# A change to a kernel

A Trainium2 kernel in raw Bass. Each change is traced through the code before it is run; then its result is given, and at the end why.

## The inputs

From the reference program:

~~~python
D_MODEL = 1024
BATCH = 1
SEQ = 256
DEPTH = 2
DEC_BATCH = 1
DEC_SEQ = 32
PAST_LEN = 512
CHUNK = 64
MIX_WIDTH = D_MODEL
C_CONV = MIX_WIDTH // 2
CONV_WIDTH = 31
N_HEADS = 8
HEAD_DIM = (MIX_WIDTH - C_CONV) // N_HEADS
ATT_WIDTH = N_HEADS * HEAD_DIM
N_IDX_HEADS = 8
IDX_DIM = 64
MAX_TOPK = 256
Q_BLOCK = 128
D_FF = 2816
ROPE_THETA = 10000.0
EPS = 1e-6
ATT_SCALE = HEAD_DIM ** -0.5
IDX_SCALE = IDX_DIM ** -0.5
IDX_HEAD_SCALE = N_IDX_HEADS ** -0.5
IN_COLS = 2 * C_CONV + 3 * ATT_WIDTH + N_IDX_HEADS * IDX_DIM + IDX_DIM + N_IDX_HEADS
kernel_name = 'hymba_conformer_dsa_stream_step'
_drawn_inputs = setup_inputs
def setup_inputs(seed: int = 0) -> dict:
    key = jax.random.key(seed)
    ks = jax.random.split(key, 24)
    f32 = jnp.float32
    def nrm(k, shape, scale):
        return jax.random.normal(k, shape, f32) * scale
    def gain(k, shape):
        return 1.0 + 0.02 * jax.random.normal(k, shape, f32)
    return {
        'x_prompt': nrm(ks[0], (BATCH, SEQ, D_MODEL), 1.0),
        'x_sample': nrm(ks[1], (DEC_BATCH, DEC_SEQ, D_MODEL), 1.0),
        'cache_k': nrm(ks[2], (DEPTH, DEC_BATCH, PAST_LEN, N_HEADS, HEAD_DIM), 1.0),
        'cache_v': nrm(ks[3], (DEPTH, DEC_BATCH, PAST_LEN, N_HEADS, HEAD_DIM), 1.0),
        'cache_kidx': nrm(ks[4], (DEPTH, DEC_BATCH, PAST_LEN, IDX_DIM), 1.0),
        'state_conv': nrm(ks[5], (DEPTH, DEC_BATCH, CONV_WIDTH - 1, C_CONV), 0.5),
        'ffn1_norm_pre': gain(ks[6], (DEPTH, D_MODEL)),
        'ffn1_norm_post': gain(ks[7], (DEPTH, D_MODEL)),
        'ffn1_w_up': nrm(ks[8], (DEPTH, D_MODEL, 2 * D_FF), D_MODEL ** -0.5),
        'ffn1_w_down': nrm(ks[9], (DEPTH, D_FF, D_MODEL), D_FF ** -0.5),
        'mix_norm_pre': gain(ks[10], (DEPTH, D_MODEL)),
        'mix_norm_post': gain(ks[11], (DEPTH, D_MODEL)),
        'w_in': nrm(ks[12], (DEPTH, D_MODEL, IN_COLS), D_MODEL ** -0.5),
        'conv_w': nrm(ks[13], (DEPTH, CONV_WIDTH, C_CONV), CONV_WIDTH ** -0.5),
        'conv_b': nrm(ks[14], (DEPTH, C_CONV), 0.02),
        'conv_ln_g': gain(ks[15], (DEPTH, C_CONV)),
        'conv_ln_b': nrm(ks[16], (DEPTH, C_CONV), 0.02),
        'w_out': nrm(ks[17], (DEPTH, MIX_WIDTH, D_MODEL), MIX_WIDTH ** -0.5),
        'ffn2_norm_pre': gain(ks[18], (DEPTH, D_MODEL)),
        'ffn2_norm_post': gain(ks[19], (DEPTH, D_MODEL)),
        'ffn2_w_up': nrm(ks[20], (DEPTH, D_MODEL, 2 * D_FF), D_MODEL ** -0.5),
        'ffn2_w_down': nrm(ks[21], (DEPTH, D_FF, D_MODEL), D_FF ** -0.5),
    }
def setup_inputs(seed=0):
    import zlib
    import numpy as np
    out = dict(_drawn_inputs(seed))
    spreads = {}
    factors = {'ffn2_norm_pre': 3.009, 'ffn2_norm_post': 3.907}
    for name, (base, spread) in spreads.items():
        noise = np.random.default_rng([zlib.crc32(name.encode()), seed]).standard_normal(out[name].shape)
        drawn = base * np.exp(spread * noise) if base else spread * noise
        out[name] = __import__('jax').numpy.asarray(drawn.astype(out[name].dtype))
    for name, factor in factors.items():
        out[name] = (out[name] * factor).astype(out[name].dtype)
    return out
~~~

## The kernel

This version passes the check below. Parts that the changes do not touch are left out, as marked.

~~~python
from contextlib import ExitStack
import numpy as np
import concourse.bass as bass
from concourse import mybir
F32 = mybir.dt.float32
F32R = mybir.dt.float32r
ALU = mybir.AluOpType
ACT = mybir.ActivationFunctionType
AX_X = mybir.AxisListType.X
P = 128
D = 1024
SEQ = 256
DEC = 32
T = SEQ + DEC
PAST = 512
SKEYS = PAST + DEC
DEPTH = 2
DFF = 2816
KD = D // P
KF = DFF // P
CC = 512
CT = CC // P
TAPS = 31
HIST = TAPS - 1
HEADS = 8
HD = 64
# ... lines 27 to 35 left out
TOK = [(0, 128), (128, 128), (256, 32)]
# ... lines 37 to 39 left out
WIDX = 2 * HD + HEADS
EXT = HIST + SEQ + HIST + DEC
CO = EXT - HIST
# ... lines 43 to 50 stand in the diff
    return (f // 2) * U_LAYER + (f % 2) * (U_UP + U_DOWN + U_IN + U_OUT)
def mix_unit(m):
    return m * U_LAYER + U_UP + U_DOWN
def gain(n, l, c):
    return (n * DEPTH + l) * KD + c
def cvec(n, l, ct):
    return 6 * DEPTH * KD + (n * DEPTH + l) * CT + ct
def build(nc, ins, consts, outs):
    (y_prompt, y_sample, prompt_k, prompt_v, prompt_ki, prompt_conv,
     sample_k, sample_v, sample_ki, sample_conv) = outs
    with ExitStack() as ctx:
# ... lines 62 to 64 left out
        at = [0]
        def sb(name, shape, dt=F32):
            size = int(np.prod(shape[1:])) * 4
            t = nc.alloc_sbuf_tensor_at(name, list(shape), dt, offset=BASE + at[0])
            at[0] += (size + 31) // 32 * 32
            assert at[0] <= SIZE - 64, (name, at[0])
            return t
        def sem(name):
            return ctx.enter_context(nc.semaphore(name))
# ... lines 74 to 77 left out
        hh = sb("hh", [P, KD, T], F32R)
        hl = sb("hl", [P, KD, T], F32R)
        y = sb("y", [P, KD * T])
        cinv = sb("cinv", [P, CO])
        accx = sb("accx", [P, T])
        sq = sb("sq", [P, 2, T])
        ysq = sb("ysq", [P, 2 * T])
        acc = sb("acc", [P, T])
        root = sb("root", [P, T])
# ... lines 87 to 92 stand in the diff
        ghi = sb("ghi", [P, KF * T], F32R)
        glo = sb("glo", [P, KF * T], F32R)
        g_end = at[0]
        proj_at = at[0]
        proj = sb("proj", [P, 24 * T])
        ident = sb("ident", [P, P])
        ones = sb("ones", [P, P])
# ... lines 100 to 102 left out
        par = sb("par", [P, 120])
        taps = sb("taps", [P, DEPTH * CT * TAPS])
        ext = sb("ext", [P, CT, EXT])
        kiT = sb("kiT", [P, T])
# ... lines 107 to 115 left out
        stat = sb("stat", [P, 10 * 8])
        statein = sb("statein", [HIST, CC])
# ... lines 118 to 129 stand in the diff
        ropb = sb("ropb", [P, T])
        kc_at = at[0]
# ... lines 132 to 134 left out
        kirow = sb("kirow", [P, 3, HD])
        assert at[0] <= g_end, at[0] - g_end
        at[0] = g_at
        kTs = sb("kTs", [P, 4, SKEYS])
# ... lines 139 to 146 stand in the diff
        yc = sb("yc", [P, CT, CO])
        crow = sb("crow", [HIST, 2, CC])
        assert at[0] <= proj_at + Q * T * 4
        at[0] = g_at
        xrow = sb("xrow", [P, 3, D])
        prow = sb("prow", [120, P])
        trow = sb("trow", [TAPS, DEPTH * CC])
        ps = ctx.enter_context(nc.psum_tensor("ps", [P, 8 * 512], F32))
        def bank(b, rows=slice(0, P), lo=0, n=T):
            return ps[rows, 512 * b + lo:512 * b + lo + n]
# ... lines 157 to 165 left out
        w_used = sem("w_used")
        x_ready = sem("x_ready")
# ... lines 168 to 172 left out
        hh_ready = sem("hh_ready")
        hl_ready = sem("hl_ready")
# ... lines 175 to 179 left out
        glo_ready = sem("glo_ready")
        ysq_ready = sem("ysq_ready")
        y_saved = sem("y_saved")
        acc_ready = sem("acc_ready")
        ss_done = sem("ss_done")
        proj_saved = sem("proj_saved")
        tail_in = sem("tail_in")
        tail_hi = sem("tail_hi")
        tail_lo = sem("tail_lo")
# ... lines 189 to 210 left out
        u_ready = sem("u_ready")
        st_T = sem("st_T")
        st_ready = sem("st_ready")
# ... lines 214 to 219 stand in the diff
        csq_used = sem("csq_used")
        croot_ready = sem("croot_ready")
# ... lines 222 to 227 left out
        krow_T = sem("krow_T")
# ... lines 229 to 235 left out
        pv_done = sem("pv_done")
# ... lines 237 to 242 left out
        act_chain = sem("act_chain")
# ... lines 244 to 249 left out
        def _(sp):
# ... lines 251 to 259 left out
            def down_step(f, i):
                w = w_of[f % 2][1]
                u = ffn_unit(f) + U_UP
                for r in range(6):
                    d, part = divmod(r, 3)
                    load(r % 2, u + 12 * i + 2 * r - 2,
                         strip_view(w, f // 2, part * 8 * P, PARTS[part] * P, (2 * i + d) * STRIP), PARTS[part])
            def in_step(m, i, c0):
                u = mix_unit(m)
                load(0, u + 4 * i - 2, strip_view("w_in", m, 0, D, c0))
                load(1, u + 4 * i, strip_view("w_in", m, 0, D, c0 + STRIP))
# ... lines 271 to 295 left out
        def _(act):
            n_chain = [0]
            def link(ins_):
                n_chain[0] += 1
                ins_.then_inc(act_chain, 1)
                act.wait_ge(act_chain, n_chain[0])
            def split_hi(unit, raw_slot, split_slot, half, raw_count, n=8, old=True):
                act.wait_ge(loaded[raw_slot], 16 * raw_count)
                if old:
                    act.wait_ge(w_used, unit - 3)
                act.activation(whi[:, split_slot, 0:n, :], raw[:, raw_slot, 0:n, half * P:(half + 1) * P],
                               ACT.Copy).then_inc(hi_ready, 1)
            def split_quad(u0, i, rel, down_raw=None, old=True):
                q, half = divmod(rel, 2)
                split_hi(u0 + 4 * i + rel, q, rel, half, u0 // 4 + i + 1, 8, old)
            def split_x(s, hq, g):
                for c in range(KD):
                    act.wait_ge(x_ready, 8 * s + c + 1)
                    act.activation(hh[:, c, :], x[:, c, :], ACT.Copy, scale=par[:, g + c:g + c + 1]).then_inc(hh_ready, 1)
# ... lines 315 to 317 left out
            def pre_root(s):
                act.wait_ge(sx_done, s + 1)
                act.activation(root[:], bank(6), ACT.Sqrt, bias=epsc[:, 0:1], scale=1.0 / D).then_inc(root_ready, 1)
            def post_root(s, half_step):
                k = 4.0 if half_step else 1.0
                act.wait_ge(ss_done, s + 1)
                act.activation(root[:], bank(6), ACT.Sqrt, bias=epsc[:, 1:2] if half_step else epsc[:, 0:1],
# ... lines 325 to 331 stand in the diff
                link(act.activation(stat[:, 79:80], epsc[:, 0:1], ACT.Sqrt))
# ... lines 333 to 349 stand in the diff
                sqrt_table()
                ud = u + U_UP
                def ahead(i, j, last):
                    jj = j + 4
                    if jj < 12:
                        r, half = divmod(jj, 2)
                        split_hi(ud + 12 * i + jj, r % 2, jj % 4, half, ud // 4 + 3 * i + r // 2 + 1, PARTS[r % 3])
                    elif not last:
                        r, half = divmod(jj - 12, 2)
                        split_hi(ud + 12 * i + jj, r % 2, jj % 4, half, ud // 4 + 3 * i + 3 + r // 2 + 1, 8)
# ... lines 360 to 368 stand in the diff
                else:
                    down_step(0, False)
                    down_step(1, True)
                post_root(s, True)
            def mixer(m, s):
                u = mix_unit(m)
                act.wait_ge(tail_in, 48 * (m + 1))
                act.activation(wthi[:], wtail[:], ACT.Copy).then_inc(tail_hi, 1)
                def in_step(i, first):
                    for j in range(4):
# ... lines 379 to 386 stand in the diff
                act.activation(wiT[:], bank(5, slice(0, HEADS)), ACT.Copy).then_inc(tail_saved, 1)
                act.wait_ge(kidx_T, m + 1)
                act.activation(kiTs[:, 0:PAST], bank(5, n=PAST), ACT.Copy).then_inc(kiTs_ready, 1)
                for hp in range(4):
                    act.wait_ge(kcT_done, 4 * m + hp + 1)
                    act.activation(kTs[:, hp, 0:PAST], bank(hp, n=PAST), ACT.Copy).then_inc(kTs_ready, 1)
                act.wait_ge(rope_done, 13 * m + 5)
                act.activation(kiTs[:, PAST:SKEYS], kiT[:, SEQ:T], ACT.Copy).then_inc(kiTs_ready, 1)
                for g in range(2):
                    act.wait_ge(lgS_done, 2 * m + g + 1)
                    act.activation(relS[:, g, :], bank(2 * g, n=SKEYS), ACT.Relu, scale=HD ** -0.5).then_inc(relS_ready, 1)
                for h in range(HEADS):
# ... lines 399 to 401 left out
                    act.activation(relP[:, h % 2, :], bank(6 + h % 2, n=384), ACT.Relu,
                                   scale=HD ** -0.5).then_inc(rel_ready, 1)
                with act.Fori(1, 4) as i:
                    in_step(i, False)
                act.wait_ge(st_T, m + 1)
                act.activation(ext[:, :, HIST + SEQ:HIST + SEQ + HIST],
# ... lines 408 to 415 stand in the diff
                                   scale=rtok[0:n, tt:tt + 1]).then_inc(vrow_ready, 1)
                for hp in range(4):
                    act.wait_ge(rope_done, 13 * m + 5 + 4 + hp + 1)
                    act.activation(kTs[:, hp, PAST:SKEYS], proj[:, (K + hp) * T + SEQ:(K + hp + 1) * T],
                                   ACT.Copy).then_inc(kTs_ready, 1)
                def softmax_exp(n):
                    act.wait_ge(max_ready, 10 * m + n + 1)
                    spans = [(0, SKEYS)] if n < 2 else [(0, P), (P, 384)]
                    for j, (a, b) in enumerate(spans):
                        last = act.activation(prob[:, n % 2, a:b], prob[:, n % 2, a:b], ACT.Exp,
                                              bias=stat[:, 8 * n + 2 + j:8 * n + 3 + j],
                                              accum_out=stat[:, 8 * n + 4 + j:8 * n + 5 + j])
                    last.then_inc(exp_ready, 1)
                def save_pT(n):
# ... lines 430 to 432 left out
                    if n < 2:
                        act.activation(probT[:, n % 2, 0:512], bank(4, n=512), ACT.Copy)
                        act.activation(probT[0:DEC, n % 2, 512:640], bank(5, slice(0, DEC), n=P),
                                       ACT.Copy).then_inc(pT_ready, 1)
                    else:
                        act.activation(probT[:, n % 2, 0:384], bank(4 + n % 2, n=384), ACT.Copy).then_inc(pT_ready, 1)
                def save_att(n):
                    if n == 1:
                        act.wait_ge(pv_done, 10 * m + 2)
                        act.activation(y[:, 4 * T:8 * T].rearrange("p (c t) -> p c t", c=4)[:, :, SEQ:T],
                                       bank(7, n=P).rearrange("p (c t) -> p c t", c=4), ACT.Copy).then_inc(att_saved, 1)
                    elif n % 2:
                        hp = (n - 2) // 2
# ... lines 446 to 456 stand in the diff
                        for ct in range(CT):
                            act.wait_ge(dev_ready, 4 * m + ct + 1)
                            if ct >= 2:
                                act.wait_ge(csq_used, 4 * m + ct - 1)
                            act.activation(y[:, (ct % 2) * CO:(ct % 2 + 1) * CO], yc[:, ct, :],
                                           ACT.Square).then_inc(csq_ready, 1)
                    if n == 8:
                        act.wait_ge(csq_used, 4 * m + 4)
                        act.activation(cinv[:], bank(3, n=CO), ACT.Sqrt, bias=epsc[:, 0:1],
                                       scale=1.0 / CC).then_inc(croot_ready, 1)
                save_att(9)
                for ct in range(CT):
                    act.wait_ge(cn_ready, 4 * m + ct + 1)
                    for src, dst, n in ((0, 0, SEQ), (SAMPLE_AT, SEQ, DEC)):
                        last = act.activation(y[:, ct * T + dst:ct * T + dst + n], yc[:, ct, src:src + n], ACT.Silu,
                                              bias=par[:, cvec(2, m, ct):cvec(2, m, ct) + 1],
                                              scale=par[:, cvec(1, m, ct):cvec(1, m, ct) + 1])
                    link(last)
                    act.activation(hh[:, ct, :], y[:, ct * T:(ct + 1) * T], ACT.Copy).then_inc(hh_ready, 1)
                sqrt_table()
                for g in range(2):
                    act.wait_ge(crow_T, 2 * m + g + 1)
                    act.activation(crow[:, g, :], bank(2 * g + 1, slice(0, HIST), n=CC), ACT.Copy).then_inc(crow_ready, 1)
                for tt, b in enumerate((0, 2, 1)):
                    n = TOK[tt][1]
                    act.wait_ge(krow_T, 4 * m + tt + 1)
                    act.activation(krow[0:n, tt, :], bank(b, slice(0, n), n=CC), ACT.Copy).then_inc(krow_ready, 1)
                act.wait_ge(krow_T, 4 * m + 4)
                for tt, (t0, n) in enumerate(TOK):
                    last = act.activation(kirow[0:n, tt, :], bank(3, slice(0, n), HD * tt, HD), ACT.Copy)
                last.then_inc(krow_ready, 1)
# ... lines 488 to 495 stand in the diff
            for name, dst in (("ident", ident), ("swap", swap), ("cosT", cosT), ("sinT", sinT), ("stack", stack)):
                act.dma_start(dst[:], consts[name]).then_inc(const_in, 16)
            for n, name in enumerate(("ffn1_norm_pre", "ffn1_norm_post", "mix_norm_pre", "mix_norm_post",
                                      "ffn2_norm_pre", "ffn2_norm_post")):
                r = gain(n, 0, 0)
                act.dma_start(prow[r:r + DEPTH * KD, :], ins[name].rearrange("l (c p) -> (l c) p", p=P)).then_inc(par_in, 16)
            for n, name in enumerate(("conv_b", "conv_ln_g", "conv_ln_b")):
                r = cvec(n, 0, 0)
                act.dma_start(prow[r:r + DEPTH * CT, :], ins[name].rearrange("l (c p) -> (l c) p", p=P)).then_inc(par_in, 16)
# ... lines 505 to 508 left out
            act.activation(taps[:], bank(5, n=DEPTH * CT * TAPS), ACT.Copy).then_inc(par_ready, 1)
# ... lines 510 to 520 left out
            for n in range(6):
                tt, half = divmod(n, 2)
                act.wait_ge(yT_done, n + 1)
                k = TOK[tt][1]
                act.activation(xrow[0:k, tt, half * 512:(half + 1) * 512], bank(n, slice(0, k), n=512),
                               ACT.Copy).then_inc(yrow_ready, 1)
        @block.vector
        def _(dve):
            n_chain = [0]
            def link(ins_):
                n_chain[0] += 1
                ins_.then_inc(dve_chain, 1)
                dve.wait_ge(dve_chain, n_chain[0])
            def split_lo(unit, raw_slot, split_slot, half, n=8):
                dve.wait_ge(hi_ready, unit + 1)
                cols = slice(half * P, (half + 1) * P)
                dve.tensor_tensor(wlo[:, split_slot, 0:n, :], raw[:, raw_slot, 0:n, cols],
                                  whi[:, split_slot, 0:n, :].bitcast(F32), ALU.subtract).then_inc(lo_ready, 1)
            def split_quad(u0, i, rel):
                q, half = divmod(rel, 2)
                split_lo(u0 + 4 * i + rel, q, rel, half)
            def low_x(hq, g, c):
                dve.wait_ge(hh_ready, 8 * hq + c + 1)
                dve.scalar_tensor_tensor(out=hl[:, c, :], in0=x[:, c, :], scalar=par[:, g + c:g + c + 1],
                                         in1=hh[:, c, :].bitcast(F32), op0=ALU.mult, op1=ALU.subtract).then_inc(hl_ready, 1)
            def rms_x(s):
                dve.wait_ge(root_ready, 2 * s + 1)
                dve.reciprocal(rinv[:], root[:]).then_inc(r_ready, 1)
                dve.wait_ge(r_ready, s + 1)
            def clear_acc(s):
# ... lines 551 to 557 stand in the diff
                link(dve.reciprocal(rinv[:], root[:]))
                dve.wait_ge(y_saved, 8 * s + 8)
                for c in range(KD):
                    k = slice((c % 2) * T, (c % 2 + 1) * T)
                    link(dve.scalar_tensor_tensor(out=upd[:, k], in0=y[:, c * T:(c + 1) * T],
                                                  scalar=par[:, g + c:g + c + 1], in1=rinv[:],
                                                  op0=ALU.mult, op1=ALU.mult))
                    dve.tensor_tensor(x[:, c, :], x[:, c, :], upd[:, k], ALU.add).then_inc(x_ready, 1)
                    if hq_next is not None and c >= 1:
                        low_x(hq_next, g_next, c - 1)
                if hq_next is not None:
# ... lines 569 to 581 stand in the diff
                                          ghi[:, bass.ds((2 * i + j) * T, T)].bitcast(F32),
                                          ALU.subtract).then_inc(glo_ready, 1)
                    for j in range(2):
                        dve.wait_ge(w_used, u + 4 * i + 2 + j + 1)
                        if not first:
                            dve.wait_ge(glo_ready, KF * f + 2 * i + j - 1)
                        dve.tensor_tensor(gt[:, j * T:(j + 1) * T], bank(b0[2 + j]), rinv[:],
                                          ALU.mult).then_inc(up_ready, 1)
                        dve.wait_ge(up_ready, KF * f + 2 * i + j + 1)
                        dve.wait_ge(silu_ready, KF * f + 2 * i + j + 1)
                        dve.tensor_tensor(gt[:, j * T:(j + 1) * T], gt[:, j * T:(j + 1) * T],
                                          sil[:, j * T:(j + 1) * T], ALU.mult).then_inc(gt_ready, 1)
                        split_quad(u + 4, i, 2 + j)
                        low(j)
                up_step(0, True)
                with dve.Fori(1, UP_STEPS) as i:
                    up_step(i, False)
                ud = u + U_UP
                clear_acc(s)
# ... lines 601 to 618 stand in the diff
                if k:
                    dve.wait_ge(rope_done, 13 * m + k)
                link(dve.tensor_tensor(ropa[:], tile, cosR[:], ALU.mult))
                link(dve.tensor_tensor(ropb[:], bank(b), sinR[:], ALU.mult))
                dve.tensor_tensor(tile, ropa[:], ropb[:], ALU.add).then_inc(rope_done, 1)
            def top_k(rows, a, b, k):
                for _ in range(k // 8):
# ... lines 626 to 631 stand in the diff
                for k in range(4):
                    rope(m, k, proj[:, (QI + k) * T:(QI + k + 1) * T], 6 + k % 2)
                rope(m, 4, kiT[:], 6)
                dve.wait_ge(wi_T, m + 1)
                dve.tensor_copy(rtok[:, 0:2], bank(4, lo=24, n=2))
                link(dve.tensor_copy(rtok[0:DEC, 2:3], bank(4, slice(0, DEC), 26, 1)))
                for tt, (t0, n) in enumerate(TOK):
                    last = dve.tensor_scalar(wrow[0:n, 8 * tt:8 * tt + 8], bank(4, slice(0, n), 8 * tt, 8),
# ... lines 640 to 662 left out
                dve.tensor_copy(score[0:DEC, 384:928], bank(4, slice(0, DEC), n=SKEYS)).then_inc(scoreS_saved, 1)
# ... lines 664 to 680 left out
                dve.tensor_tensor(ext[:, :, HIST:HIST + SEQ], pa[:, :, 0:SEQ], pg[:, :, 0:SEQ], ALU.mult)
                dve.tensor_tensor(ext[:, :, EXT - DEC:EXT], pa[:, :, SEQ:T], pg[:, :, SEQ:T],
                                  ALU.mult).then_inc(u_ready, 1)
# ... lines 684 to 703 stand in the diff
                    dve.wait_ge(s_done, 10 * m + n + 1)
                    if n >= 2:
# ... lines 706 to 708 left out
                    for j, (a, b) in enumerate(spans):
# ... lines 710 to 725 left out
                def low_mix(k, c):
                    dve.wait_ge(hh_ready, 8 * (4 * m + 2) + k + 1)
                    dve.tensor_tensor(hl[:, c, :], y[:, c * T:(c + 1) * T], hh[:, c, :].bitcast(F32),
                                      ALU.subtract).then_inc(hl_ready, 1)
                softmax_max(0)
                for n in range(10):
# ... lines 732 to 735 left out
                    if n == 6:
                        dve.wait_ge(mu_done, m + 1)
                        for ct in range(CT):
                            dve.scalar_tensor_tensor(out=yc[:, ct, :], in0=bank(1, n=CO), scalar=-1.0 / CC,
                                                     in1=yc[:, ct, :], op0=ALU.mult, op1=ALU.add).then_inc(dev_ready, 1)
# ... lines 741 to 744 left out
                for ct in range(CT):
                    dve.tensor_tensor(yc[:, ct, :], yc[:, ct, :], cinv[:], ALU.mult).then_inc(cn_ready, 1)
                low_mix(3, 7)
# ... lines 748 to 754 stand in the diff
            dve.memset(epsc[:, 0:1], EPS)
            dve.memset(epsc[:, 1:2], 4.0 * EPS)
            dve.memset(ext[:, :, 0:HIST], 0.0).then_inc(ms_ready, 1)
            dve.wait_ge(par_ready, 1)
            for c in range(KD):
                dve.wait_ge(x_T, c + 1)
                dve.tensor_copy(x[:, c, :], bank(c % 4)).then_inc(x_ready, 1)
# ... lines 762 to 766 left out
            for l in range(DEPTH):
                ffn(2 * l, 3 * l, gain(1, l, 0), 4 * l + 1, gain(2, l, 0))
                mixer(l, 3 * l + 1, gain(3, l, 0), 4 * l + 3, gain(4, l, 0))
                dve.wait_ge(lo_ready, ffn_unit(2 * l + 1) + 4)
                ffn(2 * l + 1, 3 * l + 2, gain(5, l, 0), *((4 * l + 4, gain(0, l + 1, 0)) if l < DEPTH - 1 else (None, None)))
        @block.gpsimd
        def _(pool):
            def split_lo(unit, raw_slot, split_slot, half):
                pool.wait_ge(hi_ready, unit + 1)
                cols = slice(half * P, (half + 1) * P)
                pool.tensor_tensor(wlo[:, split_slot, :, :], raw[:, raw_slot, :, cols],
                                   whi[:, split_slot, :, :].bitcast(F32), ALU.subtract).then_inc(lo_ready, 1)
# ... lines 779 to 781 left out
            def sum_x(s):
                pool.wait_ge(sq_ready, 8 * s + 1)
                pool.memset(accx[:], 0.0).then_inc(accx_ready, 2)
                for c in range(KD):
                    pool.wait_ge(sq_ready, 8 * s + c + 1)
                    pool.wait_ge(accx_ready, 10 * s + c + 2)
                    pool.tensor_tensor(accx[:], accx[:], sq[:, c % 2, :], ALU.add).then_inc(accx_ready, 1)
# ... lines 789 to 812 stand in the diff
                pool.dma_start(sample_conv[m, 0], crow[:, 1, :]).then_inc(rows_out, 16)
                for ready, need, buf, pr, sa in ((vrow_ready, 3 * m + 3, vrow, prompt_v, sample_v),
# ... lines 815 to 824 left out
            pool.wait_ge(rows_out, 16 * 8 * DEPTH)
        @block.tensor
        def _(pe):
            def triple(out, slot, k, hi, lo, start, stop):
                pe.matmul(out, wlo[:, slot, k, :], hi, start=start, stop=False)
                pe.matmul(out, whi[:, slot, k, :], lo, start=False, stop=False)
                return pe.matmul(out, whi[:, slot, k, :], hi, start=False, stop=stop)
# ... lines 832 to 845 stand in the diff
                    pe.wait_ge(lo_ready, u + 4 * i + rel + 1)
                    pe.wait_ge(gr_ready if rel < 2 else up_ready, KF * f + 2 * i + rel % 2 - 1)
                    for k in range(KD):
                        last = triple(bank(rel), rel, k, hh[:, k, :], hl[:, k, :], k == 0, k == KD - 1)
                    last.then_inc(w_used, 1)
            def down_step(f, s, i, first):
                ud = ffn_unit(f) + U_UP
                for d in range(2):
                    for part in range(3):
                        for col in range(2):
                            j = 6 * d + 2 * part + col
                            pe.wait_ge(lo_ready, ud + 12 * i + j + 1)
                            if part == 0:
                                if first:
                                    pe.wait_ge(gr_ready if d == 0 else up_ready, KF * f + KF)
                                else:
                                    pe.wait_ge(y_saved, 8 * s + 4 * i + 2 * d + col - 3)
                            if first and d == 0 and col == 0:
                                pe.wait_ge(glo_ready, KF * f + 8 * part + PARTS[part])
                            for k in range(PARTS[part]):
                                kk = 8 * part + k
                                last = triple(bank(2 * d + col), j % 4, k, ghi[:, kk * T:(kk + 1) * T],
# ... lines 868 to 885 stand in the diff
                        o = bank(b, slice(0, n))
                        pe.matmul(o, wtlo[:, k, c0:c0 + n], hh[:, k, :], start=(k == 0), stop=False)
                        pe.matmul(o, wthi[:, k, c0:c0 + n], hl[:, k, :], start=False, stop=False)
                        last = pe.matmul(o, wthi[:, k, c0:c0 + n], hh[:, k, :], start=False, stop=(k == KD - 1))
# ... lines 890 to 945 left out
                def in_step(i):
                    for rel in range(4):
                        pe.wait_ge(lo_ready, u + 4 * i + rel + 1)
                        pe.wait_ge(proj_saved, 24 * m + 4 * i + rel - 3)
                        for k in range(KD):
                            last = triple(bank(rel), rel, k, hh[:, k, :], hl[:, k, :], k == 0, k == KD - 1)
                        last.then_inc(w_used, 1)
# ... lines 953 to 974 left out
                for tt, (t0, n) in enumerate(TOK):
                    for c in range(4):
                        o = (V + c) * T + t0
# ... lines 978 to 984 stand in the diff
                def conv_var():
                    for ct in range(CT):
                        pe.wait_ge(csq_ready, 4 * m + ct + 1)
                        pe.matmul(bank(3, n=CO), ones[:], y[:, (ct % 2) * CO:(ct % 2 + 1) * CO], start=(ct == 0),
                                  stop=(ct == CT - 1)).then_inc(csq_used, 1)
# ... lines 990 to 1066 left out
                pe.wait_ge(croot_ready, m + 1)
                for g, c0 in enumerate((SEQ, EXT - HIST)):
# ... lines 1069 to 1096 stand in the diff
            for j in range(DEPTH * CT):
                last = pe.transpose(bank(5, lo=TAPS * j, n=TAPS), trow[:, j * P:(j + 1) * P], ident[0:TAPS, 0:TAPS])
            last.then_inc(par_T, 1)
            pe.wait_ge(x_in, 32)
            for c in range(KD):
                if c >= 4:
                    pe.wait_ge(x_ready, c - 3)
# ... lines 1104 to 1112 left out
            pe.wait_ge(x_ready, 8 * 6 + 8)
            for n in range(6):
                tt, half = divmod(n, 2)
                t0, k = TOK[tt]
# ... lines 1117 to 1125 left out
def shape_constants():
# ... lines 1127 to 1137 left out
    return {"ident": np.eye(P, dtype=f), "swap": swap, "stack": np.tile(np.eye(DEC, dtype=f), (4, 1)),
# ... lines 1139 to 1156 left out
~~~

## The check

Each version is built for the chip and then run in the instruction-level simulator with its race detector on. The run must end, and the outputs must be finite and agree with the reference within bounds. A version can fail by a data race, a semaphore race, a deadlock, NaN or inf, wrong values, a read of memory that it has not written, or a refusal by the build. The simulator fills memory that was never written with NaN and refuses most reads of bytes that still belong to an earlier tile. The race detector takes semaphore waits and drains, with what follows from them, as order. Queue order serves between TensorE's matmuls and transposes, except in the row-tile case below; on another engine it does not order a compute instruction's write after an earlier compute instruction's read, whatever the distance. It also counts as data races, when nothing orders them, two engines on one PSUM bank and 32-partition quadrant, reads included; two matmuls from different row tiles of one tiling mode into one bank and quadrant; and two Pool instructions in which different Q7 cores both read or both write the same 16 partitions, the cores being counted from each operand's start partition. A wait on an engine's compute instruction covers its earlier compute instructions. Most reads of SBUF or PSUM bytes last written under another tensor's name are refused, padding included.

## Change 1, to the kernel above

~~~diff
--- before.py
+++ after.py
@@ -43,8 +43,11 @@
 SAMPLE_AT = SEQ + HIST
 U_UP, U_DOWN, U_IN, U_OUT = 4 * UP_STEPS, 24, 24, 8
 U_LAYER = 2 * (U_UP + U_DOWN) + U_IN + U_OUT
-CONV_EARLY = 76
+CV = CT - 1
+CONV_FIRST = 12
+CONV_EARLY = 30
 CONV_ITEM = 10
+MERGED = 5
 PARTS = (8, 8, 6)
 QI, A, G, Q, K, V = 0, 4, 8, 12, 16, 20
 def ffn_unit(f):
@@ -87,6 +90,7 @@
         rinv = sb("rinv", [P, T])
         shared_a = at[0]
         upd = sb("upd", [P, 2 * T])
+        tail_at = at[0]
         sil = sb("sil", [P, 2 * T])
         gt = sb("gt", [P, 2 * T])
         g_at = at[0]
@@ -118,12 +122,12 @@
         cosR = sb("cosR", [P, T])
         sinR = sb("sinR", [P, T])
         at[0] = g_at
-        wtail = sb("wtail", [P, KD, WIDX])
         wthi = sb("wthi", [P, KD, WIDX], F32R)
         wtlo = sb("wtlo", [P, KD, WIDX], F32R)
         rel_at = at[0]
         relP = sb("relP", [P, 2, 384])
         relS = sb("relS", [P, 2, SKEYS])
+        kidx_at = at[0]
         kidx = sb("kidx", [P, 4, 2 * HD])
         kiTs = sb("kiTs", [P, SKEYS])
         ropa = sb("ropa", [P, T])
@@ -139,8 +143,14 @@
         at[0] = rel_at
         prob = sb("prob", [P, 2, SKEYS])
         maskS = sb("maskS", [P, SKEYS])
+        at[0] = kidx_at
+        prod = sb("prod", [P, 3, CO])
+        assert at[0] <= kc_at
         at[0] = kc_at
         krow = sb("krow", [P, 3, CC])
+        at[0] = tail_at
+        wtail = sb("wtail", [P, KD, WIDX])
+        assert at[0] <= g_at
         at[0] = shared_a
         probT = sb("probT", [P, 2, 640])
         at[0] = proj_at + A * T * 4
@@ -214,6 +224,8 @@
         crow_T = sem("crow_T")
         crow_ready = sem("crow_ready")
         conv_ready = sem("conv_ready")
+        prod_ready = sem("prod_ready")
+        pconv_ready = sem("pconv_ready")
         mu_done = sem("mu_done")
         dev_ready = sem("dev_ready")
         csq_ready = sem("csq_ready")
@@ -325,7 +337,7 @@
                                scale=k / D).then_inc(root_ready, 1)
             def save_y(s, c, b, slot, unit):
                 act.wait_ge(w_used, unit + 1)
-                act.wait_ge(acc_ready, 10 * s + c + 1)
+                act.wait_ge(acc_ready, 9 * s + c + 1)
                 act.activation(ysq[:, slot * T:(slot + 1) * T], bank(b), ACT.Square).then_inc(ysq_ready, 1)
                 act.activation(y[:, bass.ds(c * T, T)], bank(b), ACT.Copy).then_inc(y_saved, 1)
             def sqrt_table():
@@ -333,17 +345,21 @@
             def ffn(f, s):
                 u = ffn_unit(f)
                 def up_step(i, first):
+                    if first:
+                        split_quad(u + 4, i, 0)
+                        split_quad(u + 4, i, 1)
+                        pre_root(s)
                     for j in range(2):
                         act.wait_ge(gr_ready, KF * f + 2 * i + j + 1)
                         act.activation(sil[:, j * T:(j + 1) * T], sil[:, j * T:(j + 1) * T],
                                        ACT.Silu).then_inc(silu_ready, 1)
-                        split_quad(u + 4, i, j)
+                        if not first:
+                            split_quad(u + 4, i, j)
                     for j in range(2):
                         split_quad(u + 4, i, 2 + j)
                         act.wait_ge(gt_ready, KF * f + 2 * i + j + 1)
                         act.activation(ghi[:, bass.ds((2 * i + j) * T, T)], gt[:, j * T:(j + 1) * T],
                                        ACT.Copy).then_inc(ghi_ready, 1)
-                pre_root(s)
                 up_step(0, True)
                 with act.Fori(1, UP_STEPS) as i:
                     up_step(i, False)
@@ -360,9 +376,9 @@
                 def down_step(i, last):
                     for d in range(2):
                         for j in range(6):
+                            if j >= 4:
+                                save_y(s, 4 * i + 2 * d + j - 4, 2 * d + j - 4, j - 4, ud + 12 * i + 6 * d + j)
                             ahead(i, 6 * d + j, last)
-                        for col in range(2):
-                            save_y(s, 4 * i + 2 * d + col, 2 * d + col, col, ud + 12 * i + 6 * d + 4 + col)
                 if f < 2 * DEPTH - 1:
                     with act.Fori(0, 2) as i:
                         down_step(i, False)
@@ -379,8 +395,9 @@
                         act.wait_ge(w_used, u + 4 * i + j + 1)
                         act.activation(proj[:, bass.ds((4 * i + j) * T, T)], bank(j), ACT.Copy).then_inc(proj_saved, 1)
                         split_quad(u + 4, i, j)
+                        if first and j == 1:
+                            pre_root(s)
                 in_step(0, True)
-                pre_root(s)
                 act.wait_ge(tail_done, 2 * m + 1)
                 act.activation(kiT[:], bank(4), ACT.Copy).then_inc(tail_saved, 1)
                 act.wait_ge(tail_done, 2 * m + 2)
@@ -408,8 +425,22 @@
                                bank(5, n=CT * HIST).rearrange("p (c t) -> p c t", c=CT), ACT.Copy).then_inc(st_ready, 1)
                 act.wait_ge(glu_r, m + 1)
                 act.activation(proj[:, G * T:Q * T], proj[:, G * T:Q * T], ACT.Sigmoid).then_inc(sig_ready, 1)
-                with act.Fori(4, 6) as i:
-                    in_step(i, False)
+                def products(first, last_):
+                    for k in range(first, min(last_, TAPS)):
+                        c = (m * CT + CV) * TAPS + k
+                        if k == 0:
+                            act.wait_ge(u_ready, m + 1)
+                            ins_ = act.activation(yc[:, CV, :], ext[:, CV, 0:CO], ACT.Identity, scale=taps[:, c:c + 1],
+                                                  bias=par[:, cvec(0, m, CV):cvec(0, m, CV) + 1])
+                        else:
+                            if k > 3:
+                                act.wait_ge(pconv_ready, m * (TAPS - 1) + k - 3)
+                            ins_ = act.activation(prod[:, k % 3, :], ext[:, CV, k:k + CO], ACT.Copy,
+                                                  scale=taps[:, c:c + 1])
+                        ins_.then_inc(prod_ready, 1)
+                in_step(4, False)
+                products(0, 4)
+                in_step(5, False)
                 for tt, (t0, n) in enumerate(TOK):
                     act.wait_ge(vrow_T, 3 * m + tt + 1)
                     act.activation(vrow[0:n, tt, :], bank(tt, slice(0, n), n=CC), ACT.Copy,
@@ -446,11 +477,13 @@
                         act.wait_ge(pv_done, 10 * m + n + 1)
                         link(act.activation(y[:, (4 + hp) * T:(4 + hp) * T + SEQ], bank(6 + hp % 2, n=SEQ), ACT.Copy))
                         act.activation(hh[:, 4 + hp, :], y[:, (4 + hp) * T:(5 + hp) * T], ACT.Copy).then_inc(hh_ready, 1)
+                products(4, 7)
                 softmax_exp(0)
                 for n in range(10):
                     if n < 9:
                         softmax_exp(n + 1)
                     save_pT(n)
+                    products(7 + 4 * n, 11 + 4 * n)
                     if n >= 1:
                         save_att(n - 1)
                     if n == 7:
@@ -488,8 +521,11 @@
                 uo = u + U_IN
                 for i in range(2):
                     for j in range(4):
-                        split_quad(uo + 4, i, j)
+                        if i == 0:
+                            split_quad(uo + 4, i, j)
                         save_y(s, 4 * i + j, j if i else 4 + j, j % 2, uo + 4 * i + j)
+                        if i:
+                            split_quad(uo + 4, i, j)
                 post_root(s, False)
             act.dma_start(xrow[:, 0:2, :], ins["x_prompt"][0].rearrange("(j p) d -> p j d", p=P)).then_inc(x_in, 16)
             act.dma_start(xrow[0:DEC, 2, :], ins["x_sample"][0]).then_inc(x_in, 16)
@@ -551,7 +587,7 @@
                 dve.memset(acc[:], 0.0).then_inc(acc_ready, 2)
             def add_sq(s, c, slot):
                 dve.wait_ge(ysq_ready, 8 * s + c + 1)
-                dve.wait_ge(acc_ready, 10 * s + c + 2)
+                dve.wait_ge(acc_ready, 9 * s + c + 2)
                 dve.tensor_tensor(acc[:], acc[:], ysq[:, slot * T:(slot + 1) * T], ALU.add).then_inc(acc_ready, 1)
             def residual(s, g, hq_next, g_next):
                 dve.wait_ge(root_ready, 2 * s + 2)
@@ -569,13 +605,17 @@
                     low_x(hq_next, g_next, KD - 1)
             def ffn(f, s, g, hq_next, g_next):
                 u = ffn_unit(f)
-                rms_x(s)
                 def up_step(i, first):
+                    if first:
+                        split_quad(u + 4, i, 0)
+                        split_quad(u + 4, i, 1)
+                        rms_x(s)
                     b0 = (4, 5, 7, 3) if first else (0, 1, 2, 3)
                     for j in range(2):
                         dve.wait_ge(w_used, u + 4 * i + j + 1)
                         dve.tensor_tensor(sil[:, j * T:(j + 1) * T], bank(b0[j]), rinv[:], ALU.mult).then_inc(gr_ready, 1)
-                        split_quad(u + 4, i, j)
+                        if not first:
+                            split_quad(u + 4, i, j)
                     def low(j):
                         dve.wait_ge(ghi_ready, KF * f + 2 * i + j + 1)
                         dve.tensor_tensor(glo[:, bass.ds((2 * i + j) * T, T)], gt[:, j * T:(j + 1) * T],
@@ -601,18 +641,15 @@
                 def down_step(i, last):
                     for d in range(2):
                         for j in range(6):
+                            c = 4 * i + 2 * d + j - 4
+                            if j >= 4 and c < KD - 1:
+                                add_sq(s, c, j - 4)
                             jj = 6 * d + j + 4
                             r, half = divmod(jj % 12, 2)
                             if jj < 12 or not last:
                                 split_lo(ud + 12 * i + jj, r % 2, jj % 4, half, PARTS[r % 3] if jj < 12 else 8)
-                        for col in range(2):
-                            add_sq(s, 4 * i + 2 * d + col, col)
-                if f < 2 * DEPTH - 1:
-                    with dve.Fori(0, 2) as i:
-                        down_step(i, False)
-                else:
-                    down_step(0, False)
-                    down_step(1, True)
+                down_step(0, False)
+                down_step(1, f == 2 * DEPTH - 1)
                 residual(s, g, hq_next, g_next)
             def rope(m, k, tile, b):
                 dve.wait_ge(rope_mm, 13 * m + k + 1)
@@ -626,6 +663,8 @@
                     link(dve.max(m8[rows, :], score[rows, a:b]))
                     link(dve.match_replace(score[rows, a:b], m8[rows, :], score[rows, a:b], TAKEN))
             def mixer(m, s, g, hq_next, g_next):
+                dve.wait_ge(tail_hi, m + 1)
+                dve.tensor_tensor(wtlo[:], wtail[:], wthi[:].bitcast(F32), ALU.subtract).then_inc(tail_lo, 1)
                 rms_x(s)
                 dve.tensor_tensor(cosR[:], cosT[:], rinv[:], ALU.mult)
                 link(dve.tensor_tensor(sinR[:], sinT[:], rinv[:], ALU.mult))
@@ -684,20 +723,21 @@
                 dve.wait_ge(u_ready, m + 1)
                 dve.wait_ge(st_ready, m + 1)
                 def conv(first, last_):
-                    for k, ct in (divmod(j, CT) for j in range(first, min(last_, TAPS * CT))):
+                    for k, ct in (divmod(j, CV) for j in range(first, min(last_, TAPS * CV))):
                         w = taps[:, (m * CT + ct) * TAPS + k:(m * CT + ct) * TAPS + k + 1]
                         src = ext[:, ct, k:k + CO]
                         if k == 0:
                             ins_ = dve.tensor_scalar(yc[:, ct, :], src, w, par[:, cvec(0, m, ct):cvec(0, m, ct) + 1],
                                                      ALU.mult, ALU.add)
                         else:
-                            dve.wait_ge(conv_ready, (m * TAPS + k - 1) * CT + ct + 1)
+                            dve.wait_ge(conv_ready, (m * TAPS + k - 1) * CV + ct + 1)
                             ins_ = dve.scalar_tensor_tensor(out=yc[:, ct, :], in0=src, scalar=w, in1=yc[:, ct, :],
                                                             op0=ALU.mult, op1=ALU.add)
                         ins_.then_inc(conv_ready, 1)
+                conv(0, CONV_FIRST)
                 for k in range(5, 9):
                     rope(m, k, proj[:, (Q + k - 5) * T:(Q + k - 4) * T], 4 + (k - 5))
-                conv(0, CONV_EARLY)
+                conv(CONV_FIRST, CONV_EARLY)
                 for k in range(9, 13):
                     rope(m, k, proj[:, (Q + k - 5) * T:(Q + k - 4) * T], 4 + (k - 9))
                 def softmax_max(n):
@@ -748,7 +788,7 @@
                 for ct in range(CT):
                     low_mix(4 + ct, ct)
                 clear_acc(s)
-                for c in range(KD):
+                for c in range(KD - 1):
                     add_sq(s, c, c % 2)
                 residual(s, g, hq_next, g_next)
             dve.memset(ones[:], 1.0)
@@ -789,24 +829,28 @@
             sum_x(0)
             for m in range(DEPTH):
                 u = mix_unit(m)
-                sum_x(3 * m + 1)
-                pool.wait_ge(x_ready, 8 * (3 * m + 1) + 8)
+                pool.wait_ge(glo_ready, KF * (2 * m + 1))
                 w_in = ins["w_in"][m].rearrange("(k p) n -> p k n", p=P)
                 for d, (c0, n) in ((0, (KI_COL, HD)), (HD, (KI_COL, HD)), (2 * HD, (KI_COL + HD, HEADS))):
                     with nc.allow_non_contiguous_dma(reason="8 head-weight columns"):
                         pool.dma_start(wtail[:, :, d:d + n], w_in[:, :, c0:c0 + n]).then_inc(tail_in, 16)
+                sum_x(3 * m + 1)
+                pool.wait_ge(x_ready, 8 * (3 * m + 1) + 8)
                 kix = ins["cache_kidx"][m, 0].rearrange("(j p) d -> p j d", p=P)
                 pool.dma_start(kidx[:, :, 0:HD], kix).then_inc(kidx_in, 16)
                 pool.dma_start(kidx[:, :, HD:2 * HD], kix).then_inc(kidx_in, 16)
                 pool.dma_start(kc[:], ins["cache_k"][m, 0].rearrange("(j p) h d -> p j (h d)", p=P)).then_inc(kc_in, 16)
                 pool.dma_start(vc[:], ins["cache_v"][m, 0].rearrange("(j p) h d -> p j (h d)", p=P)).then_inc(vc_in, 16)
                 pool.dma_start(statein[:], ins["state_conv"][m, 0]).then_inc(state_in, 16)
-                pool.wait_ge(tail_hi, m + 1)
-                pool.tensor_tensor(wtlo[:], wtail[:], wthi[:].bitcast(F32), ALU.subtract).then_inc(tail_lo, 1)
                 pool.wait_ge(lo_ready, u + 4)
                 step(u + 4, 0)
                 with pool.Fori(1, 6) as i:
                     step(u + 4, i)
+                for k in range(1, TAPS):
+                    pool.wait_ge(prod_ready, m * TAPS + k + 1)
+                    if k > 1:
+                        pool.wait_ge(pconv_ready, m * (TAPS - 1) + k - 1)
+                    pool.tensor_tensor(yc[:, CV, :], yc[:, CV, :], prod[:, k % 3, :], ALU.add).then_inc(pconv_ready, 1)
                 step(u + U_IN + 4, 0)
                 pool.wait_ge(crow_ready, 2 * m + 2)
                 pool.dma_start(prompt_conv[m, 0], crow[:, 0, :]).then_inc(rows_out, 16)
@@ -832,14 +876,27 @@
             def sum_squares(s):
                 pe.wait_ge(accx_ready, 10 * s + 10)
                 pe.matmul(bank(6), ones[:], accx[:], start=True, stop=True).then_inc(sx_done, 1)
-            def first_step(u0, hq, banks, order=range(KD)):
+            def sum_y(s):
+                pe.wait_ge(acc_ready, 9 * s + 9)
+                pe.matmul(bank(6), ones[:], acc[:], start=True, stop=False)
+                pe.wait_ge(ysq_ready, 8 * s + 8)
+                pe.matmul(bank(6), ones[:], ysq[:, T:2 * T], start=False, stop=True).then_inc(ss_done, 1)
+            def first_step(u0, hq, banks, order=range(KD), s=None, between=None):
                 pe.wait_ge(lo_ready, u0 + 4)
-                for n, k in enumerate(order):
+                for n, k in enumerate(order[:MERGED]):
                     pe.wait_ge(hl_ready, 8 * hq + n + 1)
                     for rel in range(4):
-                        last = triple(bank(banks[rel]), rel, k, hh[:, k, :], hl[:, k, :], n == 0, n == KD - 1)
-                        if n == KD - 1:
-                            last.then_inc(w_used, 1)
+                        triple(bank(banks[rel]), rel, k, hh[:, k, :], hl[:, k, :], n == 0, False)
+                if between is not None:
+                    between()
+                for rel in range(4):
+                    for n, k in enumerate(order[MERGED:], MERGED):
+                        if rel == 0:
+                            pe.wait_ge(hl_ready, 8 * hq + n + 1)
+                        last = triple(bank(banks[rel]), rel, k, hh[:, k, :], hl[:, k, :], False, n == KD - 1)
+                    last.then_inc(w_used, 1)
+                    if rel == 1 and s is not None:
+                        sum_squares(s)
             def up_step(f, i):
                 u = ffn_unit(f)
                 for rel in range(4):
@@ -868,18 +925,15 @@
                                               glo[:, kk * T:(kk + 1) * T], kk == 0, kk == KF - 1)
                             last.then_inc(w_used, 1)
             def ffn(f, s, hq):
-                first_step(ffn_unit(f), hq, (4, 5, 7, 3))
-                sum_squares(s)
+                first_step(ffn_unit(f), hq, (4, 5, 7, 3), s=s)
                 with pe.Fori(1, UP_STEPS) as i:
                     up_step(f, i)
                 down_step(f, s, 0, True)
                 down_step(f, s, 1, False)
-                pe.wait_ge(acc_ready, 10 * s + 10)
-                pe.matmul(bank(6), ones[:], acc[:], start=True, stop=True).then_inc(ss_done, 1)
+                sum_y(s)
             def mixer(m, s, hq):
                 u = mix_unit(m)
-                first_step(u, hq, (0, 1, 2, 3))
-                sum_squares(s)
+                first_step(u, hq, (0, 1, 2, 3), s=s)
                 pe.wait_ge(tail_lo, m + 1)
                 for b, c0, n in ((4, 0, P), (5, P, HEADS)):
                     for k in range(KD):
@@ -978,7 +1032,8 @@
                         last = pe.transpose(bank(tt, slice(0, n), c * P, P), proj[:, o:o + n], ident[:])
                     last.then_inc(vrow_T, 1)
                 def conv_mean():
-                    pe.wait_ge(conv_ready, (m + 1) * TAPS * CT)
+                    pe.wait_ge(conv_ready, (m + 1) * TAPS * CV)
+                    pe.wait_ge(pconv_ready, (m + 1) * (TAPS - 1))
                     for ct in range(CT):
                         last = pe.matmul(bank(1, n=CO), ones[:], yc[:, ct, :], start=(ct == 0), stop=(ct == CT - 1))
                     last.then_inc(mu_done, 1)
@@ -1069,28 +1124,29 @@
                     for ct in range(CT):
                         last = pe.transpose(bank(2 * g + 1, slice(0, HIST), ct * P, P), ext[:, ct, c0:c0 + HIST], ident[:])
                     last.then_inc(crow_T, 1)
-                for tt, b in enumerate((0, 2, 1)):
+                def key_rows(tt, b):
                     t0, n = TOK[tt]
-                    if tt == 2:
-                        pe.wait_ge(crow_ready, 2 * m + 1)
                     for c in range(4):
                         o = (K + c) * T + t0
                         last = pe.transpose(bank(b, slice(0, n), c * P, P), proj[:, o:o + n], ident[:])
                     last.then_inc(krow_T, 1)
-                pe.wait_ge(crow_ready, 2 * m + 2)
-                for tt, (t0, n) in enumerate(TOK):
-                    last = pe.transpose(bank(3, slice(0, n), HD * tt, HD), kiT[0:HD, t0:t0 + n], ident[0:HD, 0:HD])
-                last.then_inc(krow_T, 1)
+                def last_rows():
+                    pe.wait_ge(crow_ready, 2 * m + 2)
+                    key_rows(2, 1)
+                    for tt, (t0, n) in enumerate(TOK):
+                        last = pe.transpose(bank(3, slice(0, n), HD * tt, HD), kiT[0:HD, t0:t0 + n], ident[0:HD, 0:HD])
+                    last.then_inc(krow_T, 1)
+                key_rows(0, 0)
+                key_rows(1, 2)
                 uo = u + U_IN
-                first_step(uo, 4 * m + 2, (4, 5, 6, 7), (4, 5, 6, 7, 0, 1, 2, 3))
+                first_step(uo, 4 * m + 2, (4, 5, 6, 7), (4, 5, 6, 7, 0, 1, 2, 3), between=last_rows)
                 pe.wait_ge(krow_ready, 4 * m + 4)
                 for rel in range(4):
                     pe.wait_ge(lo_ready, uo + 4 + rel + 1)
                     for k in range(KD):
                         last = triple(bank(rel), rel, k, hh[:, k, :], hl[:, k, :], k == 0, k == KD - 1)
                     last.then_inc(w_used, 1)
-                pe.wait_ge(acc_ready, 10 * s + 10)
-                pe.matmul(bank(6), ones[:], acc[:], start=True, stop=True).then_inc(ss_done, 1)
+                sum_y(s)
             pe.wait_ge(const_in, 16 * 5)
             pe.wait_ge(par_in, 16 * 10)
             pe.transpose(bank(7, n=120), prow[:], ident[0:120, 0:120])
~~~

### Trace

1. Hunks in order.
 - Constants: CV=3, CONV_FIRST=12, CONV_EARLY=30, MERGED=5.
 - Layout: `wtail` moves onto `sil`/`gt`; `prod` goes over `kidx`/`kiTs`; later g-region tiles shift down.
 - Two semaphores: `prod_ready`, `pconv_ready`.
 - ACT: `save_y` counts by 9; splits, `pre_root` and `save_y` are reordered; `products` is added.
 - DVE: `add_sq` counts by 9 and skips c=7; the down loop is unrolled; `wtlo` is written here; `conv` covers three channels.
 - Pool: `wtail` DMA moves earlier; 30 adds into `yc[:, CV, :]`.
 - PE: `sum_y`, a rel-major end of `first_step`, `sum_squares` inside it, `conv_mean` with two waits, key rows split up.

2. Space. `sil` and `gt` take 2304 bytes each. `wtail` is 8*136*4 = 4352, and 4352 <= 4608, so the second new assert holds. `wthi` plus `wtlo` is 8704, exactly `kTs` (4*544*4 = 8704), ending at `rel_at`. `prob` plus `maskS` is 4352+2176 = 6528, inside `relP` plus `relS` (7424). CO = 348-30 = 318; `prod` is 3816, padded to 3840. `kidx` (2048) and `kiTs` (2176) end at 4224, so `prod` never reaches `ropa`. Everything fits.

3. Is `sil`/`gt` still live when the early `wtail` DMA lands? Pool waits `glo_ready, KF * (2 * m + 1)`, the last `low(1)` of FFN f=2m. DVE reads `gt` there after `ghi_ready`, so ACT's reads of `gt` are over, and `sil` was consumed before `gt_ready`. All that `residual` writes, `upd` included, lies below `tail_at`. `probT` (5120 bytes from `shared_a`) overlaps `wtail`, but ACT writes it long after `tail_done`, which follows `tail_lo`. Closed.

4. Does `wthi` overwrite `ghi` while PE reads it? `tail_in` no longer implies `x_ready`. ACT's preceding `post_root` of the FFN waits `ss_done`, and `sum_y` follows both PE down steps. That wait closes it. DVE writes `wtlo` after `tail_hi`, which inherits the order. `kTs` now covers `wtlo`; ACT waited `tail_done, 2 * m + 2`, after PE's last tail matmul. The other g-region DMAs still wait `x_ready`.

5. `acc_ready` is 2+7 = 9 per s. For c=0 `save_y` waits 9s+1, met by the memset. For c=2, 9s+3 means add 0 is done and slot 0 is free. For c=7, 9s+8 means add 5 is done and slot 1 is free. `add_sq` c=6 waits 9s+8 and makes 9s+9. `sum_y` takes `acc` there, then slot 1 after `ysq_ready` 8s+8; both c=7 calls use slot 1 (`j - 4` with j=5, `j % 2` with j=3). Next s, c=1 overwrites slot 1 only after a memset that follows the residual, hence `ss_done`. The mixer's bank 6 held c=2; the ACT reads of it precede the Square of c=6, which `acc_ready` 9s+9 covers.

6. Down order. At j=4 ACT waits `w_used` for unit j=4, whose split was made at j=0, so PE can finish it. DVE's order, `add_sq` then `split_lo`, mirrors ACT. `ahead` asks for the same `w_used` count as the `save_y` before it. No cycle. In the mixer at i=1, the split waits uo+4+j+1, exactly what `save_y` has just met.

7. `first_step`: five merged k with start only at n=0, then three per rel, each bank stopping at n=7. It gives four `w_used` increments, as before. `sum_squares` after rel 1 needs Pool's `sum_x(s)`, fed by ACT squares made before the step. ACT's `in_step(0)` needs only u+1 and u+2 before `pre_root`; DVE's first up step issues both splits before `rms_x`, matching ACT. Bank 6 is not in (4, 5, 7, 3) or (0, 1, 2, 3).

8. Output projection. `key_rows(0, 0)` and `key_rows(1, 2)` precede it; `last_rows` waits `crow_ready` 2m+2 after five k. The fifth needs `hl` from `low_mix(4, 0)`, and ACT makes that `hh` before its crow copies. ACT then finds `krow_T` 1 and 2 ready, and 3 and 4 after `last_rows`. Banks 1 and 3 are rewritten only after both crow copies. No cycle and no conflict.

9. ACT `products`. k=0 writes `yc[:, CV, :]`, bytes 3816..5088 over old A and G columns. It waits `u_ready`, after DVE's last reads of `pa`/`pg`. Is ACT's own `ext` state write complete before k=0 reads it? DVE waits `st_ready` only after `u_ready`. The sigmoid with `sig_ready` follows that write on ACT, and the gated product in DVE consumes it, so its wait (on a left-out line) covers the state write. `Identity` with [P,1] scale and bias, and `Copy` with a [P,1] scale, take legal SBUF operands.

10. `prod` slots. k=4 writes slot 1 after `pconv_ready` m*30+1, Pool's add k=1. k=30 waits 27 and reuses slot 0. Pool waits `prod_ready` m*31+k+1 and its previous add. Total 30, as `conv_mean` asks. `kidx` and `kiTs` were last read before `kidx_T` and `lgS_done`, both waited on by ACT. In the next layer `kidx` and `kiTs` are written whole before use, so no stale name is read.

11. Progress. `products(0, 4)` needs no Pool add. `products(4, 7)` needs Pool past its step loop, whose last splits ACT made in `in_step(5)`. Products reach 31 at n=5. DVE's conv has 93 items: 30 early and 63 left at 10 per item, so seven items, n=0..6, are needed before `mu_done` is awaited at n=6. The call's line (among 732 to 735, printed before that test) is left out, as is the PE position of `conv_mean`. Also unseen is whether DVE needs PE work behind `in_step(5)` before `u_ready`. No printed line shows a cycle; a stall here is possible.

12. Conv counts: tap k waits (31m+k-1)*3+ct+1, the exact completion of the previous tap for that channel. `mu_done` carries the Pool order to DVE's mean subtraction.

13. Weighing: no certain fault appears. The riskiest new access is `wthi`/`wtlo` over `ghi`, closed by `ss_done` in `post_root`. What remains is a deadlock through the unseen placement of `conv_mean` and the DVE conv call. The forecast is a pass.

Verdict before the run: it passes the check (chance of passing: 77 in 100).

### Result

The version failed with a data race.

~~~text
PsumBankConflict: PSUM bank conflict (core 0): PE WRITE(ps) and the earlier Activation READ(ps) both use PSUM bank 7, partitions 0-31, and nothing orders them: the earlier instruction is Activation instruction #337 and engine PE is only synchronized with Activation instructions through #336.
Prior Instruction I-1225 : ACT Activation wait:S[pv_done]>=10 out=[dt.float32@y_55_set+2016:[[2304, 128], [1, 256]]] in=[dt.float32@ps_set+3584:[[4096, 128], [1, 256]], 0, 1, 0] func=ActivationFunctionType.Copy  update:S[act_chain]++1
Current Instruction I-6975 :  PE Matmult out=[dt.float32@ps_set+3584:[[4096, 128], [1, 288]]] in=[dt.float32r@hh_53_set+1152:[[2304, 128], [1, 288]], dt.float32r@wlo_51_set+3584:[[4096, 128], [1, 128]]] start_tensor_calc=True stop_tensor_calc=False tile_size=(128, 128) tile_position=(0, 0) 
~~~

## Trying a fix

The message puts a PE matmul into bank 7 (`start_tensor_calc=True`, moving `hh` at offset 1152 = 4*288, so k=4) against Activation #337, a 256-column Copy out of bank 7 after `pv_done` 10. That Copy is `save_att(9)` at m=0: hp=3, bank 6+3%2=7. The matmul opens the output `first_step`, whose n=0 writes all of banks 4 to 7 after only `hl_ready` 8*hq+1. Formerly `crow_ready` 2m+2 stood before this call, and ACT's crow copies follow `save_att(9)`. The change moved that wait into `last_rows`, behind five k. Step 8 checked banks 1 and 3 only. A repair must order PE after the bank 7 Copy. The `hh` copy following it makes `hh_ready` 8*(4m+2)+4. Waiting there keeps `last_rows` in between. Bank 6 is read before `croot_ready`, already awaited.

~~~diff
--- before.py
+++ after.py
@@ -1140,4 +1140,5 @@
                 key_rows(1, 2)
                 uo = u + U_IN
+                pe.wait_ge(hh_ready, 8 * (4 * m + 2) + 4)
                 first_step(uo, 4 * m + 2, (4, 5, 6, 7), (4, 5, 6, 7, 0, 1, 2, 3), between=last_rows)
                 pe.wait_ge(krow_ready, 4 * m + 4)
~~~

`save_att` 3, 5, 7 and 9 give the four `hh_ready` counts, so the wait follows the bank 7 Copy in both layers. ACT needs only `pv_done` 10 for the last one, which PE has issued by then, so no cycle arises. Later `hh_ready` increments come from ACT in order after the counted ones. What remains is a second fault behind this one, in the output projection, the shortened square sum or the second layer; none shows in the printed lines. Chance of passing: 85 in 100.

The patched version passed the check.

The pass confirms that the added `hh_ready` wait orders the bank 7 read before the matmuls; the patched version was not run on a chip. The patch cures the fault and keeps `last_rows` between the k groups. It gives up any start of the first three k before the last attention copy. Two wordings need correcting. `first_step` also has `pe.wait_ge(lo_ready, u0 + 4)`, so `hl_ready` is not its only wait. At m=1 the `pv_done` count is 20, not 10. That PE has issued that work by then rests on left-out lines.

## Why change 1 failed

The deciding rule is in the check's text: two engines on one PSUM bank and quadrant need an order, reads included. Before the change both `crow_ready` waits stood ahead of `first_step` and supplied it. The Trainium skill's PSUM page says the chip does not arbitrate and colliding reads return wrong data. A late ACT would also read overwritten attention. Harm is therefore possible on a chip; not run.

The trace in hindsight. Step 8 went wrong. It said "Banks 1 and 3 are rewritten only after both crow copies. No cycle and no conflict." The first of these sentences holds, and no cycle arose; "no conflict" is false. The step tested banks inside `last_rows`, but not banks 4 to 7, which the five merged k write before it.

The printed code showed the gap: the wait that covers hp=3 comes at n=3, after bank 7 has been started at n=0.

Step 13 repeated the miss by naming `wthi`/`wtlo` over `ghi` as the riskiest access and leaving only a deadlock open. The stall that step 11 held possible did not occur in the patched version, which keeps the same products and conv schedule. The other counts, such as 9 per s for `acc_ready` and 30 for `pconv_ready`, hold on recount.

To carry over. When a semaphore wait moves below a group of matmuls, list every PSUM bank those matmuls write and find, for each, the order that covers the last access to it, read or write, by another engine. A wait that comes with a later k does not protect a bank started at the first.
